# A change to a kernel

A Trainium2 kernel in Tile for eight cores. Each change is traced through the code before it is run; then its result is given, and at the end why.

## The inputs

From the reference program:

~~~python
D_MODEL = 1024
BATCH = 1
SEQ = 512
DEPTH = 2
DEC_BATCH = 1
DEC_SEQ = 512
PAST_LEN = 128
HEAD_DIM = 128
N_MEM = 256
MEM_HEADS = 4
MEM_WIDTH = MEM_HEADS * HEAD_DIM
DIL_GROUPS = ((128, 1), (512, 4), (2048, 16))
DIL_HEADS = 8
DIL_WIDTH = DIL_HEADS * HEAD_DIM
GLA_HEADS = 4
GLA_DK = D_MODEL // 2 // GLA_HEADS
GLA_DV = D_MODEL // GLA_HEADS
GLA_KW = GLA_HEADS * GLA_DK
GLA_VW = GLA_HEADS * GLA_DV
GLA_RANK = 16
GLA_TAU = 16.0
GLA_CHUNK = 64
BRANCH_A = DIL_WIDTH + MEM_WIDTH
BRANCH_B = GLA_VW + MEM_WIDTH
IN_A = 3 * len(DIL_GROUPS) * DIL_WIDTH + MEM_WIDTH + BRANCH_A
IN_B = 2 * GLA_KW + GLA_VW + 2 * GLA_RANK + MEM_WIDTH + BRANCH_B
N_A = (DEPTH + 1) // 2
N_B = DEPTH // 2
EPS = 1e-6
NEG = -1e30
kernel_name = 'hybrid_dilated_gla_memory_encoder'
F32 = jnp.float32
_drawn_inputs = setup_float32
def setup_float32(seed: int = 0) -> dict:
    key = jax.random.key(0)
    ks = jax.random.split(key, 24)
    def w(k, shape, fan_in):
        return jax.random.normal(k, shape, F32) * (fan_in ** -0.5)
    def gain(k, shape):
        return 1.0 + 0.02 * jax.random.normal(k, shape, F32)
    return {
        'x_prompt': jax.random.normal(ks[0], (BATCH, SEQ, D_MODEL), F32),
        'x_sample': jax.random.normal(ks[1], (DEC_BATCH, DEC_SEQ, D_MODEL), F32),
        'mem_prompt': jax.random.normal(ks[2], (BATCH, N_MEM, D_MODEL), F32),
        'mem_sample': jax.random.normal(ks[3], (DEC_BATCH, N_MEM, D_MODEL), F32),
        'a_ln': gain(ks[4], (N_A, D_MODEL)),
        'a_win': w(ks[5], (N_A, D_MODEL, IN_A), D_MODEL),
        'a_mln': gain(ks[6], (N_A, D_MODEL)),
        'a_wmem': w(ks[7], (N_A, D_MODEL, 2 * MEM_WIDTH), D_MODEL),
        'a_wout': w(ks[8], (N_A, BRANCH_A, D_MODEL), BRANCH_A),
        'b_ln': gain(ks[9], (N_B, D_MODEL)),
        'b_win': w(ks[10], (N_B, D_MODEL, IN_B), D_MODEL),
        'b_wg_f': w(ks[11], (N_B, GLA_RANK, GLA_KW), GLA_RANK),
        'b_bg_f': 0.1 * jax.random.normal(ks[12], (N_B, GLA_KW), F32),
        'b_wg_b': w(ks[13], (N_B, GLA_RANK, GLA_KW), GLA_RANK),
        'b_bg_b': 0.1 * jax.random.normal(ks[14], (N_B, GLA_KW), F32),
        'b_onorm': gain(ks[15], (N_B, GLA_DV)),
        'b_mln': gain(ks[16], (N_B, D_MODEL)),
        'b_wmem': w(ks[17], (N_B, D_MODEL, 2 * MEM_WIDTH), D_MODEL),
        'b_wout': w(ks[18], (N_B, BRANCH_B, D_MODEL), BRANCH_B),
        'lnf': gain(ks[19], (D_MODEL,)),
    }
def setup_float32(seed=0):
    import zlib
    import numpy as np
    out = dict(_drawn_inputs(seed))
    spreads = {}
    factors = {'a_ln': 8.0,
     'a_mln': 8.0,
     'b_ln': 3.149,
     'b_bg_f': 4.2,
     'b_bg_b': 11.96,
     'b_onorm': 55.752,
     'b_mln': 23.995,
     'lnf': 8.049}
    for name, (base, spread) in spreads.items():
        noise = np.random.default_rng([zlib.crc32(name.encode()), seed]).standard_normal(out[name].shape)
        drawn = base * np.exp(spread * noise) if base else spread * noise
        out[name] = __import__('jax').numpy.asarray(drawn.astype(out[name].dtype))
    for name, factor in factors.items():
        out[name] = (out[name] * factor).astype(out[name].dtype)
    return out
def setup_inputs():
    return {k: jnp.asarray(v).astype(jnp.bfloat16) for k, v in setup_float32(0).items()}
~~~

## The kernel

This version passes the check below. Parts that the changes do not touch are left out, as marked.

~~~python
import numpy as np
from concourse import bass, mybir
from concourse.libnrt import (
    PhysicalAddress,
    get_dma_mask_from_physical,
    logical_to_physical_core_id,
)
AF = mybir.ActivationFunctionType
OP = mybir.AluOpType
AX = mybir.AxisListType
ET = mybir.EngineType
F32 = mybir.dt.float32
F16 = mybir.dt.float16
BF16 = mybir.dt.bfloat16
D = 1024
EPS = 1e-6
INVS = 128.0 ** -0.5
def input_shard_spec():
    return {}
def _tables():
    u = np.arange(128)
    d1 = np.zeros((128, 4, 512), np.float32)
    for r in range(4):
        for rk in range(4):
            dl = np.abs(4 * (u[:, None] - u[None, :]) + (r - rk))
            d1[:, r, 128 * rk : 128 * rk + 128] = np.where(dl <= 64, dl, 1e30)
    dl = np.abs(u[:, None] - u[None, :])
    d2 = np.where(dl <= 64, dl, 1e30)
    d3 = np.where(dl % 4 == 0, dl // 4, 1e30)
    d23 = np.broadcast_to(np.concatenate([d2, d3], 1)[:, None, :], (128, 4, 256))
    dist = np.concatenate([d1, d23], 2).reshape(128, 3072).astype(np.float32)
    ident = np.eye(128, dtype=np.float32)
    mf = (u[:, None] <= u[None, :]).astype(np.float32)
# ... lines 34 to 40 stand in the diff
    base = arm.logical - me
    par = arm.node_id_4 & 1
    return me, [
# ... lines 44 to 50 left out
def _transfer(pd, mask, sem, src, dst):
    pa = PhysicalAddress.from_phys(pd)
    return bass.RemoteDMATransfer(
        dma_engine_mask=mask,
        srcs=[bass.Src(src)],
        dsts=[bass.Dst(dst, rid=pa.rid, pnc=pa.pnc, write_sem=sem)],
    )
CHIP = [list(range(8))]
def _group_send(tc, cc, sem, src_of, dst):
    for arm in tc.SwitchCoreId([ET.Pool], n=256):
        me, phys = _phys(arm)
        g0 = me - me % 4
        taken, tr = 0, []
        for j in range(4):
            m = _engines(phys[me], phys[g0 + j], taken, 4)
            taken |= m
            tr.append(_transfer(phys[g0 + j], m, sem.sem, src_of(j), dst(me % 4)))
        cc.remote_dma_fused(tr)
def kernel(tc, ins, outs):
    nc = tc.nc
    V, S, P, T = nc.vector, nc.scalar, nc.gpsimd, nc.tensor
    dist_np, ident_np, mf_np, slopes_np = _tables()
    import ml_dtypes
    dist_d = nc.inline_tensor(dist_np.astype(ml_dtypes.bfloat16), name="distc")
# ... lines 75 to 80 left out
    with ExitStack() as st:
        cp = st.enter_context(tc.sbuf_pool(name="const", bufs=1))
        wp = st.enter_context(tc.sbuf_pool(name="work", bufs=2))
        r1 = st.enter_context(tc.sbuf_pool(name="r1", bufs=1, reuse_waits="tile"))
        r2 = st.enter_context(tc.sbuf_pool(name="r2", bufs=1))
        K = 1024
        p_z = st.enter_context(tc.psum_pool(name="pz", bufs=2))
        p_s = st.enter_context(tc.psum_pool(name="ps", bufs=2))
        p_t = st.enter_context(tc.psum_pool(name="pt", bufs=1))
        p_o = st.enter_context(tc.psum_pool(name="po", bufs=1))
        def zp():
            return p_z.tile([128, 512], F32, name="zp")
        def zp16():
            return p_z.tile([128, 8, 128], F16, name="zp")
# ... lines 95 to 104 left out
        rr = nc.sync.snap(pid % 4)
        xt = r1.tile([128, 4, D], BF16, name="xt", offset=0)
        mt = cp.tile([128, 2, D], BF16, name="mt", tag="mt")
        xres = cp.tile([128, D], BF16, name="xres")
# ... lines 109 to 118 left out
        idb = cp.tile([128, 128], BF16, name="idb")
# ... lines 120 to 122 left out
        awin = wview(ins["a_win"][0])
        bwin = wview(ins["b_win"][0])
        wv = cp.tile([128, 8, 3, 256], BF16, name="wv", tag="wv")
# ... lines 126 to 128 left out
        wgm = cp.tile([128, 8, 128], BF16, name="wgm")
        def ld(out, in_):
            nc.sync.dma_start(out=out, in_=in_)
        wmem = {}
        def load_mem(nm):
            t = cp.tile([128, 8, 2, 128], BF16, name=f"w{nm}")
            v = wview(ins[nm][0])
            for c in range(2):
                ld(t[:, :, c, :], v[:, :, bass.ds(rr * 128 + 512 * c, 128)])
            wmem[nm] = t
        slope = cp.tile([128, 2], F32, name="slope")
        dist = cp.tile([128, 4, 768], BF16, name="dist", tag="dist")
        wblr = cp.tile([128, 8, 32], BF16, name="wblr")
        wbvg = cp.tile([128, 8, 512], BF16, name="wbvg")
        wbm = cp.tile([128, 8, 2, 128], BF16, name="wbm")
        wgate = cp.tile([32, 2, 128], BF16, name="wgate")
        P.memset(wgate[:], 0.0)
        bgb = cp.tile([128, 2], BF16, name="bgb")
        onb = cp.tile([128, 256], BF16, name="onb")
        lnfb = cp.tile([128, D], BF16, name="lnfb")
# ... lines 149 to 164 stand in the diff
                me, _ = _phys(arm)
                xs = ins["x_prompt" if me < 4 else "x_sample"][0]
                ms = ins["mem_prompt" if me < 4 else "mem_sample"][0]
                nc.sync.dma_start(out=mt[:], in_=ms.rearrange("(t p) d -> p t d", p=128))
                j = me % 4
                nc.sync.dma_start(out=xres[:], in_=xs[128 * j : 128 * j + 128, :])
            ld(wqm[:], awin[:, :, bass.ds(rr * 128 + 9216, 128)])
            load_mem("a_wmem")
            ld(wgm[:], awin[:, :, bass.ds(rr * 128 + 10752, 128)])
            load_mem("b_wmem")
            ld(wblr[:], bwin[:, :, 2048:2080])
            ld(wbvg[:, :, 0:256], bwin[:, :, bass.ds(rr * 256 + 1024, 256)])
            ld(wbvg[:, :, 256:512], bwin[:, :, bass.ds(rr * 256 + 2592, 256)])
            ld(wbm[:, :, 0, :], bwin[:, :, bass.ds(rr * 128 + 2080, 128)])
            ld(wbm[:, :, 1, :], bwin[:, :, bass.ds(rr * 128 + 2592 + 1024, 128)])
            for i, n in enumerate(("f", "b")):
                ld(
                    wgate[16 * i : 16 * i + 16, i, :],
                    ins["b_wg_" + n][0][:, bass.ds(rr * 128, 128)],
                )
                ld(
                    bgb[:, i : i + 1],
                    ins["b_bg_" + n][:, bass.ds(rr * 128, 128)].rearrange("a p -> p a"),
# ... lines 188 to 191 left out
            wbq = cp.tile([128, 8, 2, 128], BF16, name="wbq", tag="mt")
# ... lines 193 to 198 left out
        def evac(out, in_, scale=None, eng=None):
            flip[0] ^= 1
            if (flip[0] if eng is None else eng == "v"):
                if scale is None:
                    V.tensor_copy(out, in_)
                else:
                    V.tensor_scalar(out, in_, scale, None, OP.mult)
            else:
                if scale is None:
                    S.copy(out, in_)
                else:
                    S.activation(out, in_, AF.Copy, scale=scale)
        nhalf = cp.tile([128, 4], F32, name="nhalf")
        V.memset(nhalf[:], -0.5)
        sq_junk = cp.tile([128, D], BF16, name="sqj")
        sq_junk2 = cp.tile([128, D], BF16, name="sqj2", tag="h2s")
        def rstd_of(rs, ms):
            V.tensor_scalar(rs, ms, EPS, None, OP.add)
            P.tensor_tensor(rs, rs, nhalf[:, 0 : rs.shape[1]], OP.pow)
        def normed(x, i, nm, tag, eng):
            ss = cp.tile([128, 1], F32, name=f"ss{nm}{i}")
            rs = cp.tile([128, 1], F32, name=f"rs{nm}{i}")
            if eng == "s":
                S.activation(sq_junk[:], x[:, i, :], AF.Square, scale=1.0 / 32,
                             accum_out=ss[:])
            else:
                V.scalar_tensor_tensor(sq_junk2[:], x[:, i, :], 1.0 / 1024, x[:, i, :],
                                       OP.mult, OP.mult, accum_out=ss[:])
            rstd_of(rs[:], ss[:])
            t = cp.tile([128, 128, 8], F16, name=f"xh{nm}{i}", tag=tag)
            V.tensor_scalar(t[:], x[:, i, :].rearrange("t (p k) -> t p k", k=8), rs[:],
                            None, OP.mult)
            return t
        def gain_mul(out, ps, gi, k0, k1):
            V.tensor_tensor(
                out, ps, gf[:, gi, k0:k1].unsqueeze(2).to_broadcast([128, k1 - k0, 128]),
                OP.mult)
        hT = r2.tile([128, 8, 512], F16, name="hT", offset=0)
        def x_T():
            wps = zp()
            for i in range(11):
# ... lines 240 to 245 stand in the diff
            def rstd(r):
                rstd_of(rs[r][:], ss[r][:])
            def scale(r):
# ... lines 249 to 255 stand in the diff
                o = slice(128 * r, 128 * r + 128)
                gain_mul(hT[:, 0:5, o], ps[r][0][:, 0:5, :], 0, 0, 5)
                for k in range(5, 8):
                    S.activation(hT[:, k, o], ps[r][1][:, k, :], AF.Copy,
                                 scale=gf[:, 0, k : k + 1])
            with tc.manual_schedule(engines={ET.DVE, ET.Activation, ET.Pool}):
                for r in range(3):
                    S.activation(sq_junk[:], xt[:, r, :], AF.Square, scale=1.0 / 32,
                                 accum_out=ss[r][:])
# ... lines 265 to 285 stand in the diff
        def mem_gain(l, w):
            P.tensor_tensor(
                wmg[l][:].rearrange("p k c e -> p k (c e)"), w[:].rearrange("p k c e -> p k (c e)"),
                gf[:, 2 * l + 1, :].unsqueeze(2).to_broadcast([128, 8, 256]), OP.mult)
# ... lines 290 to 292 left out
        def mem_T(i):
            t = mh[i]
            ps = zp16()
            for k in range(8):
                T.transpose(ps[:, k, :], t[:, :, k], id16[:])
            S.copy(hmT[:, :, 128 * i : 128 * i + 128], ps[:])
        grow = cp.tile([128, D], BF16, name="grow")
        ld(grow[:], ins["b_ln"][0:1, :].to_broadcast([128, D]))
        def projT(w_of_k, n_out, rhs_of_k):
            ps = zp()
            for k in range(8):
                T.matmul(ps[0:n_out, :], w_of_k(k), rhs_of_k(k), start=k == 0, stop=k == 7)
# ... lines 305 to 319 stand in the diff
        def proj_qk(hh, i):
            ps = projT(
                lambda k: wqk[:, i, k, 128 * hh : 128 * hh + 128], 128,
# ... lines 323 to 329 stand in the diff
            th = wp.tile([128, 512], F32, name="th")
            S.activation(th[:], ps[:], AF.Tanh, scale=0.5)
            sg = cp.tile([128, 512], F32, name=nm, tag=nm)
            V.scalar_tensor_tensor(sg[:], th[:], 1.0, ps[:], OP.add, OP.mult)
            return sg
        hTk = lambda k: hT[:, k, :]
        prs = {}
        def d1(hh, r):
            sl = slice(128 * r, 128 * r + 128)
            sc = p_s.tile([128, 1024], F32, name="sc")
            T.matmul(sc[:, 0:512], qk[hh, 0][:, sl], qk[hh, 1][:], start=True, stop=True)
            for i in range(2):
                o = 512 + 128 * i
# ... lines 343 to 355 stand in the diff
            prs[hh, r] = pr
        ptt = {}
        def d2(hh, r):
            pr = prs[hh, r]
            pt = p_t.tile([128, 1024], F16, name="pt")
            for b in range(6):
                T.transpose(pt[:, 128 * b : 128 * b + 128], pr[:, 128 * b : 128 * b + 128],
                            id16[:])
            pts = wp.tile([128, 768], F16, name="pts")
            evac(pts[:], pt[:, 0:768], eng="s")
            ptt[hh, r] = pts
        def d3(hh, r, sg, dst):
            sl = slice(128 * r, 128 * r + 128)
            pts = ptt[hh, r]
            ov = p_o.tile([128, 512], F32, name="ov")
            hs = slice(128 * hh, 128 * hh + 128)
            vs = [vA[:, rk, 0, hs] for rk in range(4)] + [vA[:, r, 1, hs], vA[:, r, 2, hs]]
            for b in range(6):
                T.matmul(ov[:, 0:128], vs[b], pts[:, 128 * b : 128 * b + 128],
                         start=b == 0, stop=b == 5)
            V.tensor_tensor(
                dst[:, :, r::4],
                ov[:, 0:128].rearrange("p (j x) -> p j x", j=4),
                sg[:, sl].rearrange("p (j x) -> p j x", j=4), OP.mult,
            )
        def mem_kv(l):
            w = wmg[l]
            ps = zp()
            for k in range(8):
                T.matmul(ps[:, 0:256], w[:, k, 0, :], hmT[:, k, :], start=k == 0,
                         stop=k == 7)
            kT = cp.tile([128, 256], F16, name=f"kT{l}")
            evac(kT[:], ps[:, 0:256])
            ps = zp()
            for t in range(2):
                for k in range(8):
                    T.matmul(ps[:, 128 * t : 128 * t + 128],
                             hmT[:, k, 128 * t : 128 * t + 128], w[:, k, 1, :],
                             start=k == 0, stop=k == 7)
# ... lines 395 to 401 stand in the diff
                         kT[:], start=True, stop=True)
# ... lines 403 to 419 stand in the diff
                for t in range(2):
                    T.transpose(pt[:, 128 * (4 * t + i) : 128 * (4 * t + i) + 128],
                                pr[:, i, 128 * t : 128 * t + 128], id16[:])
            pts = wp.tile([128, 1024], F16, name="ptsm", bufs=1)
            evac(pts[:], pt[:], eng="s")
            return pts
        def m3(pts, vm, emit):
            ov = p_o.tile([128, 512], F32, name="ov")
            for t in range(2):
                T.matmul(ov[:], vm[:, t, :], pts[:, 512 * t : 512 * t + 512], start=t == 0,
                         stop=t == 1)
            emit(ov)
        def send(src_of, out, slot, nm):
            with tc.collective(replica_groups=CHIP, shared_outs=[out[:]], sems=1,
                               stream=nm) as cc:
                _group_send(tc, cc, cc.sems[0], src_of, slot)
                cc.wait_inc(cc.sems[0], 16, acquire=[out[:]])
        def emit_a(ov):
            for r in range(4):
                V.tensor_tensor(
                    yb[2][:, :, r::4],
                    ov[:, 128 * r : 128 * r + 128].rearrange("p (j x) -> p j x", j=4),
                    sgm[:, 128 * r : 128 * r + 128].rearrange("p (j x) -> p j x", j=4),
                    OP.mult,
                )
        hs = [slice(0, 512), slice(512, 1024)]
        def nodep(later, first):
            for x in later:
                tc.declare_no_dep(x.ins, first.ins, reason="they use different PSUM banks")
        def out_res(res_id, res):
            xo = p_s.tile([128, 1024], F32, name="sc")
# ... lines 451 to 462 stand in the diff
                               stop=n == len(blocks) - 1)
# ... lines 464 to 546 stand in the diff
            kt = r1.tile([128, 2, 4, 4, 128], BF16, name="kt", offset=0)
            i0 = P.memset(kt[:], 0.0)
            tc.add_manual_dep(
# ... lines 550 to 552 left out
            xh2 = cp.tile([128, 128, 8], F16, name="xh2", tag="dist")
            xgv = xg[:].rearrange("t (p k) -> t p k", k=8)
            V.tensor_scalar(xh2[:, 0:80, :], xgv[:, 0:80, :], rs2[:], None, OP.mult)
            S.activation(xh2[:, 80:128, :], xgv[:, 80:128, :], AF.Copy, scale=rs2[:])
            h2s = cp.tile([128, 8, 128], F16, name="h2s", tag="h2s")
            psa, psb = zp16(), zp16()
            for k in range(8):
                T.transpose((psa if k < 5 else psb)[:, k, :], xh2[:, :, k], id16[:])
            V.tensor_copy(h2s[:, 0:5, :], psa[:, 0:5, :])
            S.copy(h2s[:, 5:8, :], psb[:, 5:8, :])
            h2T = cp.tile([128, 4, 8, 128], F16, name="h2T", tag="wv")
            send(lambda j: h2s[:], h2T, lambda m: h2T[:, m, :, :], "h")
            x2 = cp.tile([128, D], F32, name="x2", tag="wg")
            x2a = V.tensor_copy(x2[:, 0:512], xo[:, 0:512])
            x2b = S.copy(x2[:, 512:1024], xo[:, 512:1024])
# ... lines 568 to 575 stand in the diff
            qmB = cp.tile([128, 512], F16, name="qmB", tag="qk02")
            lrT = cp.tile([32, 512], F16, name="lrT", tag="qk04")
            ab = r1.tile([128, 2, 512], F32, name="ab", offset=8 * K)
            mn = r1.tile([128, 2, 512], F32, name="mn", offset=12 * K)
            sgo = r1.tile([128, 4, 256], F32, name="sgo", offset=16 * K)
# ... lines 581 to 585 left out
            ek = cp.tile([128, 2, 512], F32, name="ek", tag="dist")
            qt = cp.tile([128, 2, 512], BF16, name="qt", tag="sg1")
            k0 = cp.tile([128, 2, 512], F32, name="k0", tag="vA")
            qin = cp.tile([128, 2, 384], BF16, name="qin")
            kin = cp.tile([128, 2, 384], BF16, name="kin")
# ... lines 591 to 597 stand in the diff
            yrM = cp.tile([128, 4, 128], BF16, name="yrM", tag="yr0")
            ybG = cp.tile([128, 4, 2, 128], BF16, name="ybG", tag="wqm")
            yrG = cp.tile([128, 4, 2, 128], BF16, name="yrG", tag="yrG")
            sso = cp.tile([128, 4], F32, name="ssg")
            rso = cp.tile([128, 4], F32, name="rsg")
            yg = cp.tile([128, 4, 256], BF16, name="yg", tag="h2s")
            P.memset(Pb[:, 0:1], 0.0)
            V.tensor_scalar(onf[:], onb[:], 0.5, None, OP.mult)
# ... lines 606 to 614 left out
            dcy = lambda d: tab[:, d, 88:90]
# ... lines 616 to 633 left out
            def exps(d):
                S.activation(ek[:, d, :], ex[:, d, :], AF.Exp, scale=-1.0 / 16)
                S.activation(eq[:, d, :], ex[:, d, :], AF.Exp, scale=1.0 / 16)
                S.activation(tab[:, d, :], tab[:, d, :], AF.Exp, scale=1.0 / 16)
            k0v = k0[:].rearrange("p d (c s i) -> p d c s i", s=4, i=32)
            def kt_mul(d, a):
                s0, s1 = (0, a + 1) if d == 0 else (a, 4)
                (P if s1 - s0 == 1 else V).tensor_tensor(
                    kt[:, d, a, :, 32 * s0 : 32 * s1].rearrange("p c (s i) -> p c s i", i=32),
                    k0v[:, d, :, s0:s1, :],
                    F4(d)[:, :, a, s0:s1].unsqueeze(3).to_broadcast([128, 4, s1 - s0, 32]), OP.mult)
            s12 = lambda ap: ap.unsqueeze(2).to_broadcast([128, 12, 32])
            def decayed(d):
                qs, ks = (slice(128, 512), slice(0, 384)) if d == 0 else (slice(0, 384), slice(128, 512))
                V.tensor_tensor(k0[:, d, :], ek[:, d, :], kB[:], OP.mult)
                V.tensor_tensor(qt[:, d, :], eq[:, d, :], qB[:], OP.mult)
                V.tensor_tensor(s32(kin[:, d, :]), s32(k0[:, d, ks]), s12(gk(d)), OP.mult)
                for a in (0, 1, 2, 3) if d == 0 else (3, 0, 1, 2):
                    kt_mul(d, a)
                P.tensor_tensor(s32(qin[:, d, :]), s32(qt[:, d, qs]), s12(gq(d)), OP.mult)
            def kin_T(d):
                pt = p_t.tile([128, 1024], BF16, name="pt")
# ... lines 656 to 690 stand in the diff
                      (att[:, 1, 128 * c : 128 * c + 128], vB[:, c, :])]
                if c > 0:
                    mm.append((qin[:, 0, 128 * (c - 1) : 128 * c], Sb[:, 0, c - 1, :]))
                if c < 3:
# ... lines 695 to 714 stand in the diff
                V.tensor_tensor(ybM[:], ov[:].rearrange("p (j t) -> p j t", j=4),
                                sgmb[:].rearrange("p (j t) -> p j t", j=4), OP.mult)
# ... lines 717 to 730 stand in the diff
                habs(0)
                hmin(1)
                S.activation(ab[:, 0, :], ab[:, 0, :], AF.Exp, scale=-1.0)
# ... lines 734 to 781 stand in the diff
            ob = cp.tile([128, D], BF16, name="ob", tag="sg0")
            fin = r2.tile([128, 8, D], BF16, name="fin", offset=0)
            xl = cp.tile([128, D], F32, name="xl", tag="wa_wmem")
            rs3, _ = out_late(xo, [(yrG[:, s, b, :], 2 * s + b) for s in range(4) for b in range(2)],
                              wob, lnfb, xl, "b")
            V.tensor_scalar(ob[:, 0:512], xl[:, 0:512], rs3[:], None, OP.mult)
            S.activation(ob[:, 512:1024], xl[:, 512:1024], AF.Copy, scale=rs3[:])
        with tc.collective(replica_groups=CHIP, shared_outs=[fin[:]], sems=4,
                           stream="f") as cc:
            sem = [cc.sems[0:2], cc.sems[2:4]]
            for arm in tc.SwitchCoreId([ET.Pool], n=256):
# ... lines 793 to 797 left out
                for h in range(2):
                    hs = slice(512 * h, 512 * h + 512)
                    if me:
                        cc.remote_dma_fused([_transfer(phys[0], m, sem[me // 4][h].sem,
                                                       ob[:, hs], fin[:, me, hs])])
# ... lines 803 to 808 left out
        for arm in tc.SwitchCoreId([ET.SP], n=256):
            me, _ = _phys(arm)
            if me == 0:
                nc.sync.dma_start(out=outs[0][0, 0:128, :], in_=ob[:])
                for h in range(2):
                    hs = slice(512 * h, 512 * h + 512)
# ... lines 815 to 819 left out
~~~

## The check

Each version is built for the chip and then run in the instruction-level simulator with its race detector on. The run must end, and the outputs must be finite and agree with the reference within bounds. A version can fail by a data race, a semaphore race, a deadlock, NaN or inf, wrong values, a read of memory that it has not written, or a refusal by the build. The simulator fills memory that was never written with NaN and refuses most reads of bytes that still belong to an earlier tile. Tile gives a tile its slot at its first write; tiles of one tag take their slots in the order in which the code first writes them, while other ready work may be reordered; a deadlock over slots is found when the kernel is built.

## Change 1, to the kernel above

~~~diff
--- before.py
+++ after.py
@@ -34,7 +34,7 @@
     slopes = np.zeros((4, 128, 2), np.float32)
     for r in range(4):
         for hh in range(2):
-            slopes[r, :, hh] = -(2.0 ** -(2 * r + hh + 1))
+            slopes[r, :, hh] = 2.0 ** -(2 * r + hh + 1)
     return dist, ident, mf, slopes
 def _phys(arm):
     me = arm.logical % 8
@@ -149,16 +149,16 @@
         mk = cp.tile([128, 2, 128], F32, name="mk")
         with tc.manual_schedule(engines={ET.SP}):
             for g in range(3):
+                ld(wv[:, :, g, :], awin[:, :, bass.ds(rr * 256 + ((3 * g + 2) * 1024), 256)])
+            for g in range(3):
                 for c in range(2):
                     ld(
                         wqk[:, 2 * g + c, :, :],
                         awin[:, :, bass.ds(rr * 256 + ((3 * g + c) * 1024), 256)],
                     )
             ld(slope[:], slope_d[bass.ds(rr, 1), :, :].rearrange("a p h -> p (a h)"))
+            ld(dist[:], dist_d.rearrange("p (r c) -> p r c", r=4))
             ld(wg[:], awin[:, :, bass.ds(rr * 256 + 9728, 256)])
-            for g in range(3):
-                ld(wv[:, :, g, :], awin[:, :, bass.ds(rr * 256 + ((3 * g + 2) * 1024), 256)])
-            ld(dist[:], dist_d.rearrange("p (r c) -> p r c", r=4))
             for i, n in enumerate(("a_mln", "b_ln", "b_mln")):
                 ld(gsb[:, i + 1, :], gain(n))
             for arm in tc.SwitchCoreId([ET.SP], n=256):
@@ -240,6 +240,7 @@
                 T.matmul(wps[:], wz[:, 0:128], wz[:], start=True, stop=True)
             ss = [cp.tile([128, 1], F32, name=f"ssx{r}") for r in range(4)]
             rs = [cp.tile([128, 1], F32, name=f"rsx{r}") for r in range(4)]
+            ss3 = cp.tile([128, 1], F32, name="ssx3b")
             xh = [r1.tile([128, 128, 8], F16, name=f"xhx{r}", offset=(8 + 2 * r) * K)
                   for r in range(4)]
             ps = {}
@@ -249,7 +250,7 @@
                 V.tensor_scalar(xh[r][:], xt[:, r, :].rearrange("t (p k) -> t p k", k=8),
                                 rs[r][:], None, OP.mult)
             def tr(r):
-                ps[r] = (zp16(), p_t.tile([128, 8, 128], F16, name="pt"))
+                ps[r] = (zp16(), (p_t, p_o)[r % 2].tile([128, 8, 128], F16, name=("pt", "ov")[r % 2]))
                 for k in range(8):
                     T.transpose(ps[r][k > 4][:, k, :], xh[r][:, :, k], id16[:])
             def out(r):
@@ -265,21 +266,24 @@
                 rstd(0)
                 scale(0)
                 tr(0)
-                V.scalar_tensor_tensor(sq_junk2[:], xt[:, 3, :], 1.0 / 1024, xt[:, 3, :],
-                                       OP.mult, OP.mult, accum_out=ss[3][:])
                 rstd(1)
-                rstd(3)
+                V.scalar_tensor_tensor(sq_junk2[:, 0:512], xt[:, 3, 0:512], 1.0 / 1024, xt[:, 3, 0:512],
+                                       OP.mult, OP.mult, accum_out=ss3[:])
+                S.activation(sq_junk[:, 512:1024], xt[:, 3, 512:1024], AF.Square, scale=1.0 / 32,
+                             accum_out=ss[3][:])
                 scale(1)
                 tr(1)
+                rstd(2)
                 out(0)
-                rstd(2)
+                V.tensor_scalar(rs[3][:], ss[3][:], ss3[:], EPS, OP.add, OP.add)
+                P.tensor_tensor(rs[3][:], rs[3][:], nhalf[:, 0:1], OP.pow)
+                scale(2)
+                tr(2)
+                out(1)
                 scale(3)
-                out(1)
-                scale(2)
                 tr(3)
+                out(2)
                 out(3)
-                tr(2)
-                out(2)
         hmT = r2.tile([128, 8, 256], F16, name="hmT", offset=8 * K)
         wmg = [cp.tile([128, 8, 2, 128], F16, name="wmga"),
                r2.tile([128, 8, 2, 128], F16, name="wmgb", offset=12 * K)]
@@ -305,15 +309,16 @@
             return ps
         vA = cp.tile([128, 4, 3, 256], F16, name="vA", tag="vA")
         def proj_v(r):
+            ps = p_s.tile([128, 1024], F32, name="sc")
             for a, b in ((0, 2), (2, 3)):
-                n = (b - a) * 256
-                ps = zp()
                 for k in range(8):
                     T.matmul(
-                        ps[:, 0:n], hT[:, k, 128 * r : 128 * r + 128],
+                        ps[:, 256 * a : 256 * b], hT[:, k, 128 * r : 128 * r + 128],
                         wv[:, k, a:b, :], start=k == 0, stop=k == 7,
                     )
-                evac(vA[:, r, a:b, :], ps[:, 0:n].rearrange("p (g c) -> p g c", c=256), eng="s")
+            evac(vA[:, r, :, :], ps[:, 0:768].rearrange("p (g c) -> p g c", c=256), eng="s")
+        def dist_scale(f):
+            P.tensor_scalar(dist[:], dist[:], f, None, OP.mult)
         yb = [cp.tile([128, 4, 128], BF16, name=f"yb{i}", tag=f"yb{i}") for i in range(3)]
         yr = [cp.tile([128, 4, 128], BF16, name=f"yr{i}", tag=f"yr{i}") for i in range(3)]
         qk = {}
@@ -323,7 +328,7 @@
                 lambda k: hT[:, k, :],
             )
             t = cp.tile([128, 512], F16, name=f"qk{hh}{i}", tag=f"qk{hh}{i}")
-            evac(t[:], ps[:], INVS if i % 2 == 0 else None)
+            evac(t[:], ps[:], -INVS if i % 2 == 0 else None)
             qk[hh, i] = t
         def silu_gate(w_of_k, rhs, nm):
             ps = projT(w_of_k, 128, rhs)
@@ -343,13 +348,12 @@
                 T.matmul(sc[:, o : o + 128], qk[hh, 2 + 2 * i][:, sl],
                          qk[hh, 3 + 2 * i][:, sl], start=True, stop=True)
             sb = wp.tile([128, 768], F32, name="sb")
-            V.scalar_tensor_tensor(sb[:], dist[:, r, :], slope[:, hh : hh + 1],
-                                   sc[:, 0:768], OP.mult, OP.add)
             nm = wp.tile([128, 1], F32, name="nm", bufs=4)
-            V.tensor_reduce(nm[:], sb[:], AX.X, OP.max, negate=True)
+            V.tensor_tensor_reduce(sb[:], dist[:, r, :], sc[:, 0:768], 1.0, 3e38, OP.add, OP.min,
+                                   nm[:])
             pr = wp.tile([128, 768], F16, name="pr")
             L = wp.tile([128, 1], F32, name="L", bufs=4)
-            S.activation(pr[:], sb[:], AF.Exp, bias=nm[:], accum_out=L[:])
+            S.activation(pr[:], sb[:], AF.Exp, bias=nm[:], scale=-1.0, accum_out=L[:])
             rl = wp.tile([128, 1], F32, name="rl", bufs=4)
             V.reciprocal(rl[:], L[:])
             V.tensor_scalar(pr[:], pr[:], rl[:], 0.5, OP.mult, OP.mult)
@@ -395,7 +399,7 @@
             vm = cp.tile([128, 2, 128], F16, name=f"vm{l}")
             evac(vm[:], ps[:, 0:256].rearrange("p (t e) -> p t e", t=2))
             return kT, vm
-        def m1(qT, kT):
+        def m1_mm(qT, kT):
             sc = p_s.tile([128, 1024], F32, name="sc")
             for i in range(4):
                 T.matmul(sc[:, 256 * i : 256 * i + 256], qT[:, 128 * i : 128 * i + 128],
@@ -403,17 +407,23 @@
             nm = wp.tile([128, 4], F32, name="nmm")
             V.tensor_reduce(nm[:], sc[:].rearrange("p (i m) -> p i m", i=4), AX.X, OP.max,
                             negate=True)
+            return sc, nm
+        def m1_exp(sc, nm):
             pr = wp.tile([128, 4, 256], F16, name="prm", bufs=1)
             L = wp.tile([128, 4], F32, name="Lm")
             for i in range(4):
                 S.activation(pr[:, i, :], sc[:, 256 * i : 256 * i + 256], AF.Exp,
                              bias=nm[:, i : i + 1], accum_out=L[:, i : i + 1])
+            return pr, L
+        def m1_norm(pr, L):
             rl = wp.tile([128, 4], F32, name="rlm")
             V.reciprocal(rl[:], L[:])
             for i in range(4):
-                V.tensor_scalar(pr[:, i, :], pr[:, i, :], rl[:, i : i + 1], 0.5, OP.mult,
+                P.tensor_scalar(pr[:, i, :], pr[:, i, :], rl[:, i : i + 1], 0.5, OP.mult,
                                 OP.mult)
             return pr
+        def m1(qT, kT):
+            return m1_norm(*m1_exp(*m1_mm(qT, kT)))
         def m2(pr):
             pt = p_t.tile([128, 1024], F16, name="pt")
             for i in range(4):
@@ -451,12 +461,13 @@
             for h in hs:
                 T.matmul(xo[:, h], res_id, res[:, h], start=True, stop=False)
             return xo
-        def out_early(xo, blocks, wo):
-            for h in hs:
+        def out_early(xo, blocks, wo, halves=(0, 1)):
+            for h in halves:
                 for l, row in blocks:
-                    T.matmul(xo[:, h], l, wo[:, row, h], start=False, stop=False)
+                    T.matmul(xo[:, hs[h]], l, wo[:, row, hs[h]], start=False, stop=False)
         def out_late(xo, blocks, wo, grow, xg, nm):
             ss = cp.tile([128, 2], F32, name=f"sso{nm}")
+            rs = cp.tile([128, 1], F32, name=f"rso{nm}")
             done = []
             for i, h in enumerate(hs):
                 mm = [T.matmul(xo[:, h], l, wo[:, row, h], start=False,
@@ -464,83 +475,88 @@
                       for n, (l, row) in enumerate(blocks)]
                 sq = S.activation(sq_junk[:, h], xo[:, h], AF.Square, scale=1.0 / 32,
                                   accum_out=ss[:, i : i + 1])
+                if i:
+                    V.tensor_scalar(rs[:], ss[:, 0:1], ss[:, 1:2], EPS, OP.add, OP.add)
+                    pw = P.tensor_tensor(rs[:], rs[:], nhalf[:, 0:1], OP.pow)
                 gm = V.tensor_tensor(xg[:, h], xo[:, h], grow[:, h], OP.mult)
                 for x in done:
                     nodep(mm + [sq, gm], x)
                 done = [sq, gm]
-            rs = cp.tile([128, 1], F32, name=f"rso{nm}")
-            V.tensor_scalar(rs[:], ss[:, 0:1], ss[:, 1:2], EPS, OP.add, OP.add)
-            return rs, P.tensor_tensor(rs[:], rs[:], nhalf[:, 0:1], OP.pow)
+            return rs, pw
         sg = [None, None]
         with tc.manual_schedule(engines={ET.PE}):
             x_T()
             woa = r1.tile([128, 12, D], BF16, name="woa", offset=0)
             ld(woa[:], ins["a_wout"][0].rearrange("(b p) n -> p b n", p=128))
+            proj_v(0)
+            proj_v(1)
             for i in range(6):
                 proj_qk(0, i)
+            dist_scale(slope[:, 0:1])
             sg[0] = silu_gate(lambda k: wg[:, k, 0:128], hTk, "sg0")
             h0 = lambda r: d3(0, r, sg[0], yb[0])
             h1 = lambda r: d3(1, r, sg[1], yb[1])
             ysend = lambda i: send(lambda j: yb[i][:, j, :], yr[i], lambda m: yr[i][:, m, :],
                                    f"y{i}")
-            proj_v(0)
             d1(0, 0)
-            proj_v(1)
+            proj_v(2)
             d1(0, 1)
-            proj_v(2)
+            proj_v(3)
             d2(0, 0)
-            proj_v(3)
-            h0(0)
-            d1(0, 2)
-            d2(0, 1)
             mem_norm(0)
             mem_norm(1)
             mem_gain(0, wmem["a_wmem"])
-            mem_gain(1, wmem["b_wmem"])
+            d1(0, 2)
             proj_qk(1, 0)
-            h0(1)
+            h0(0)
+            d2(0, 1)
             d1(0, 3)
             proj_qk(1, 1)
+            h0(1)
             d2(0, 2)
+            dist_scale(0.5)
+            mem_gain(1, wmem["b_wmem"])
+            mem_T(0)
             proj_qk(1, 2)
             h0(2)
             d2(0, 3)
-            mem_T(0)
-            proj_qk(1, 3)
-            h0(3)
-            ysend(0)
-            proj_qk(1, 4)
             mem_T(1)
-            proj_qk(1, 5)
-            kT_a, vm_a = mem_kv(0)
-            d1(1, 0)
             ps = projT(lambda k: wqm[:, k, :], 128, hTk)
             qmA = cp.tile([128, 512], F16, name="qmA")
             evac(qmA[:], ps[:], INVS)
+            h0(3)
+            ysend(0)
+            kT_a, vm_a = mem_kv(0)
+            proj_qk(1, 3)
+            prm = m1(qmA, kT_a)
+            proj_qk(1, 4)
+            proj_qk(1, 5)
+            ptm = m2(prm)
+            d1(1, 0)
+            sgm = silu_gate(lambda k: wgm[:, k, :], hTk, "sgm")
             d1(1, 1)
+            m3(ptm, vm_a, emit_a)
+            ysend(2)
             sg[1] = silu_gate(lambda k: wg[:, k, 128:256], hTk, "sg1")
             d2(1, 0)
-            prm = m1(qmA, kT_a)
-            sgm = silu_gate(lambda k: wgm[:, k, :], hTk, "sgm")
+            d1(1, 2)
             h1(0)
-            d1(1, 2)
             d2(1, 1)
-            kT_b, vm_b = mem_kv(1)
+            d1(1, 3)
             h1(1)
-            ptm = m2(prm)
-            d1(1, 3)
+            xo = out_res(idb[:], xres)
+            e0 = [(yr[0][:, s, :], 2 * s) for s in range(4)]
+            e2 = [(yr[2][:, s, :], 8 + s) for s in range(4)]
             d2(1, 2)
-            m3(ptm, vm_a, emit_a)
-            ysend(2)
+            out_early(xo, e0, woa, (0,))
             h1(2)
-            xo = out_res(idb[:], xres)
-            out_early(xo, [(yr[0][:, s, :], 2 * s) for s in range(4)], woa)
             d2(1, 3)
+            out_early(xo, e0, woa, (1,))
             h1(3)
             ysend(1)
             wob = cp.tile([128, 12, D], BF16, name="wob", tag="wqk")
             ld(wob[:], ins["b_wout"][0].rearrange("(b p) n -> p b n", p=128))
-            out_early(xo, [(yr[2][:, s, :], 8 + s) for s in range(4)], woa)
+            out_early(xo, e2, woa)
             xg = cp.tile([128, D], F32, name="xg", tag="wa_wmem")
             rs2, rs2_i = out_late(xo, [(yr[1][:, s, :], 2 * s + 1) for s in range(4)], woa, grow,
                                   xg, "a")
@@ -568,8 +584,9 @@
             nodep([x2b], x2a)
             h2k = lambda k: h2T[:, :, k, :]
             xo = out_res(id32[:], x2)
+            kT_b, vm_b = mem_kv(1)
             wps = zp()
-            for i in range(8):
+            for i in range(4):
                 T.matmul(wps[:], wz[:, 0:128], wz[:], start=True, stop=True)
             qB = cp.tile([128, 512], BF16, name="qB", tag="qk00")
             kB = cp.tile([128, 512], BF16, name="kB", tag="qk01")
@@ -591,7 +608,7 @@
             kc = cp.tile([128, 2, 3, 128], BF16, name="kc")
             vB = cp.tile([128, 4, 256], BF16, name="vB")
             Sb = cp.tile([128, 2, 3, 256], BF16, name="Sb")
-            Sf = cp.tile([128, 2, 2, 256], F32, name="Sf", tag="wmga")
+            Sf = cp.tile([128, 2, 256], F32, name="Sf", tag="wmga")
             att = cp.tile([128, 2, 512], BF16, name="att", tag="sgm")
             onf = cp.tile([128, 256], F32, name="onf", tag="qk03")
             ybM = cp.tile([128, 4, 128], BF16, name="ybM", tag="yb0")
@@ -656,35 +673,36 @@
                 for c in range(3):
                     T.transpose(pt[:, 128 * c : 128 * c + 128], kin[:, d, 128 * c : 128 * c + 128], idb[:])
                 S.copy(kc[:, d, :, :], pt[:, 0:384].rearrange("p (c i) -> p c i", c=3))
-            def val_gate(c):
+            def val_mm(c):
                 ps = zp()
                 for k in range(8):
                     T.matmul(ps[:], h2T[:, c, k, :], wbvg[:, k, :], start=k == 0, stop=k == 7)
+                th = wp.tile([128, 512], F32, name="th")
                 S.copy(vB[:, c, :], ps[:, 0:256])
-                th = wp.tile([128, 512], F32, name="th")
                 S.activation(th[:, 0:256], ps[:, 256:512], AF.Tanh, scale=0.5)
+                return c, ps, th
+            def val_gate(c, ps, th):
                 V.scalar_tensor_tensor(sgo[:, c, :], th[:, 0:256], 1.0, ps[:, 256:512], OP.add, OP.mult)
                 P.tensor_tensor(sgo[:, c, :], sgo[:, c, :], onf[:], OP.mult)
-            def state(d, step):
+            def state_mm(ps, o, d, step):
                 c = step if d == 0 else 2 - step
-                ps = zp()
-                T.matmul(ps[:, 0:256], kc[:, d, c, :], vB[:, c + d, :], start=True, stop=True)
-                if step == 0:
-                    V.tensor_copy(Sf[:, d, step % 2, :], ps[:, 0:256])
-                else:
-                    i = step - 1 if d == 0 else 2 - step
-                    V.scalar_tensor_tensor(Sf[:, d, step % 2, :], Sf[:, d, 1 - step % 2, :], dcy(d)[:, i : i + 1],
-                                           ps[:, 0:256], OP.mult, OP.add)
-                S.copy(Sb[:, d, step, :], Sf[:, d, step % 2, :])
-            def intra(d):
-                sc = p_o.tile([128, 512], F32, name="ov")
+                T.matmul(ps[:, o : o + 256], kc[:, d, c, :], vB[:, c + d, :], start=True, stop=True)
+                return ps[:, o : o + 256]
+            def state_add(out, old, d, step, new):
+                i = step - 1 if d == 0 else 2 - step
+                V.scalar_tensor_tensor(out, old, dcy(d)[:, i : i + 1], new, OP.mult, OP.add)
+            scs = {}
+            def intra_mm(d):
+                sc = scs[d] = p_o.tile([128, 512], F32, name="ov")
                 for c in range(4):
                     for a in range(4):
                         o = 128 * c + 32 * a
                         T.matmul(sc[:, o : o + 32], kt[:, d, a, c, :], qt[:, d, o : o + 32],
                                  start=True, stop=True)
+            def intra_mask(d):
                 V.tensor_tensor(
-                    att[:, d, :].rearrange("p (c i) -> p c i", c=4), sc[:].rearrange("p (c i) -> p c i", c=4),
+                    att[:, d, :].rearrange("p (c i) -> p c i", c=4),
+                    scs[d][:].rearrange("p (c i) -> p c i", c=4),
                     mk[:, d, :].unsqueeze(1).to_broadcast([128, 4, 128]), OP.mult)
             def chunk_out(og, i, c):
                 mm = [(att[:, 0, 128 * c : 128 * c + 128], vB[:, c, :]),
@@ -695,20 +713,22 @@
                     mm.append((qin[:, 1, 128 * c : 128 * c + 128], Sb[:, 1, 2 - c, :]))
                 for n, (l, r_) in enumerate(mm):
                     T.matmul(og[:, 256 * i : 256 * i + 256], l, r_, start=n == 0, stop=n == len(mm) - 1)
+            dg = cp.tile([128, 4, 128], BF16, name="dg")
             def pair_norm(og, p):
                 for i in range(2):
                     S.activation(sq_junk[:, 0:256], og[:, 256 * i : 256 * i + 256], AF.Square,
                                  scale=1.0 / 16, accum_out=sso[:, 2 * p + i : 2 * p + i + 1])
                 rstd_of(rso[:, 2 * p : 2 * p + 2], sso[:, 2 * p : 2 * p + 2])
-            def pair_gate(og, p, cs):
+            def pair_gate(og, cs):
                 for i, c in enumerate(cs):
-                    V.scalar_tensor_tensor(yg[:, c, :], og[:, 256 * i : 256 * i + 256],
-                                           rso[:, 2 * p + i : 2 * p + i + 1], sgo[:, c, :], OP.mult, OP.mult)
+                    V.tensor_tensor(yg[:, c, :], og[:, 256 * i : 256 * i + 256], sgo[:, c, :], OP.mult)
             def pair_T(p, cs):
-                pt = (p_t, p_o)[p].tile([128, 2, 2, 128], BF16, name=("pt", "ov")[p])
+                pt = (p_t, p_o)[p].tile([128, 2, 2, 128], F32, name=("pt", "ov")[p])
                 for i, c in enumerate(cs):
+                    V.tensor_scalar(dg[:, c, :], idb[:], rso[:, 2 * p + i : 2 * p + i + 1], None, OP.mult)
                     for b in range(2):
-                        T.transpose(pt[:, i, b, :], yg[:, c, 128 * b : 128 * b + 128], idb[:])
+                        T.matmul(pt[:, i, b, :], yg[:, c, 128 * b : 128 * b + 128], dg[:, c, :],
+                                 start=True, stop=True)
                 st = cs[1] - cs[0]
                 (S.copy if p == 0 else V.tensor_copy)(ybG[:, cs[0] : cs[1] + 1 : st, :, :], pt[:])
             def emit_b(ov):
@@ -717,14 +737,14 @@
             with tc.manual_schedule(engines={ET.DVE, ET.Activation, ET.Pool}):
                 ps = projT(lambda k: wblr[:, k, :], 32, h2k)
                 V.tensor_copy(lrT[:], ps[0:32, :])
-                kps = zp()
-                kmm = lambda a, b: [T.matmul(kps[:], wbq[:, k, 1, :], h2k(k), start=k == 0, stop=k == 7)
+                mps = zp()
+                mmm = lambda a, b: [T.matmul(mps[:], wbm[:, k, 0, :], h2k(k), start=k == 0, stop=k == 7)
                                     for k in range(a, b)]
-                kmm(0, 4)
+                mmm(0, 4)
                 lg = [p_o.tile([128, 512], F32, name="ov"), p_t.tile([128, 512], F32, name="pt")]
                 for d in range(2):
                     T.matmul(lg[d][:], wgate[:, d, :], lrT[:], start=True, stop=True)
-                kmm(4, 8)
+                mmm(4, 8)
                 habs = lambda d: S.activation(ab[:, d, :], lg[d][:], AF.Abs, bias=bgf[:, d : d + 1])
                 hmin = lambda d: V.tensor_scalar(mn[:, d, :], lg[d][:], bgf[:, d : d + 1], 0.0, OP.add,
                                                  OP.min)
@@ -734,48 +754,69 @@
                 hmin(0)
                 habs(1)
                 S.activation(ab[:, 1, :], ab[:, 1, :], AF.Exp, scale=-1.0)
-                evac(kB[:], kps[:], eng="v")
+                evac(qmB[:], mps[:], INVS, eng="v")
                 for d in range(2):
                     S.activation(ab[:, d, :], ab[:, d, :], AF.Ln, bias=1.0)
+                kps = zp()
+                kmm = lambda a, b: [T.matmul(kps[:], wbq[:, k, 1, :], h2k(k), start=k == 0, stop=k == 7)
+                                    for k in range(a, b)]
+                kmm(0, 3)
+                sm = m1_mm(qmB, kT_b)
+                kmm(3, 8)
+                evac(kB[:], kps[:], eng="s")
                 ps = projT(lambda k: wbq[:, k, 0, :], 128, h2k)
-                evac(qB[:], ps[:], INVS, eng="s")
                 V.tensor_tensor_scan(Pf[:], mn[:, 0, :], ab[:, 0, :], 0.0, OP.add, OP.subtract)
                 refs(0)
                 exps(0)
+                evac(qB[:], ps[:], INVS, eng="s")
                 V.tensor_tensor_scan(Pb[:, 1:513], mn[:, 1, :], ab[:, 1, :], 0.0, OP.add, OP.subtract)
                 refs(1)
-                ps = projT(lambda k: wbm[:, k, 0, :], 128, h2k)
-                evac(qmB[:], ps[:], INVS, eng="s")
                 exps(1)
                 decayed(0)
-                val_gate(0)
-                prm = m1(qmB, kT_b)
+                prm = m1_exp(*sm)
+                vg0 = val_mm(0)
+                vg3 = val_mm(3)
+                prm = m1_norm(*prm)
+                kin_T(0)
+                val_gate(*vg0)
+                decayed(1)
+                intra_mm(0)
                 sgmb = silu_gate(lambda k: wbm[:, k, 1, :], h2k, "sgmb")
-                decayed(1)
-                val_gate(3)
-                kin_T(0)
-                intra(0)
-                val_gate(1)
+                val_gate(*vg3)
+                intra_mask(0)
+                vg1 = val_mm(1)
                 kin_T(1)
-                state(0, 0)
-                state(1, 0)
+                intra_mm(1)
+                val_gate(*vg1)
                 ptm = m2(prm)
-                val_gate(2)
-                state(0, 1)
+                vg2 = val_mm(2)
+                intra_mask(1)
+                pz = p_s.tile([128, 1024], F32, name="sc")
+                s00 = state_mm(pz, 0, 0, 0)
+                s01 = state_mm(pz, 256, 0, 1)
+                s10 = state_mm(pz, 512, 1, 0)
+                s11 = state_mm(pz, 768, 1, 1)
+                pw = p_t.tile([128, 512], F32, name="pt")
+                s02 = state_mm(pw, 0, 0, 2)
+                s12 = state_mm(pw, 256, 1, 2)
+                S.copy(Sb[:, :, 0, :], pz[:].rearrange("p (d s v) -> p d s v", d=2, s=2)[:, :, 0, :])
+                state_add(Sf[:, 0, :], s00, 0, 1, s01)
+                state_add(Sf[:, 1, :], s10, 1, 1, s11)
+                S.copy(Sb[:, :, 1, :], Sf[:])
+                state_add(Sb[:, 0, 2, :], Sf[:, 0, :], 0, 2, s02)
+                state_add(Sb[:, 1, 2, :], Sf[:, 1, :], 1, 2, s12)
+                val_gate(*vg2)
                 m3(ptm, vm_b, emit_b)
                 send(lambda j: ybM[:, j, :], yrM, lambda m: yrM[:, m, :], "ym")
-                intra(1)
-                state(1, 1)
-                state(0, 2)
-                state(1, 2)
                 og = [zp(), zp()]
                 pairs = ((1, 2), (0, 3))
                 for p in range(2):
                     for i, c in enumerate(pairs[p]):
                         chunk_out(og[p], i, c)
+                for p in range(2):
                     pair_norm(og[p], p)
+                    pair_gate(og[p], pairs[p])
                 for p in range(2):
-                    pair_gate(og[p], p, pairs[p])
                     pair_T(p, pairs[p])
                 send(lambda j: ybG[:, j, :, :], yrG, lambda m: yrG[:, m, :, :], "yg")
             out_early(xo, [(yrM[:, s, :], 8 + s) for s in range(4)], wob)
~~~

### Trace

1. Hunks in order.
- Slope table: sign flipped to positive.
- SP loads: `wv` moves first, `dist` moves before `wg`.
- `x_T`: new `ss3`; transposes alternate `p_t`/`p_o`; row 3's square is split over V and S; tail reordered.
- `proj_v`: one two-bank `p_s` tile; new `dist_scale` on Pool.
- `proj_qk`: `-INVS`. `d1`: `tensor_tensor_reduce` with min, Exp with `scale=-1.0`.
- `m1` in three parts, its scaling on Pool.
- `out_early` by halves; `out_late` computes `rs` earlier.
- Main order changed; `mem_kv(1)` moves after the second `out_res`.
- `Sf` loses a dimension; `state` becomes `state_mm` and `state_add`; intra, norm, gate and transpose are split; new `dg`.

2. Sign algebra. Does the softmax still hold? Query tiles i = 0, 2, 4 are scaled by `-INVS`, so `sc` = -s. `dist_scale(slope[:, 0:1])` makes `dist` 2^-(2r+1)·distance, and `sb` = slope·distance - s. `nm` is min(sb); Exp sees -sb + nm = (s - slope·distance) - max. Masked entries stay about 1e30 or 1e26 and give 0. Head 1 needs 2^-(2r+2), exactly half, and `dist_scale(0.5)` stands after `d1(0, 3)` and before `d1(1, 0)`. Powers of two are exact in bf16. `qmA` keeps `INVS` and uses `m1`, which kept max. `d1`'s V instruction has one SBUF and one PSUM tensor. The algebra agrees.

3. `x_T` slots. `wps` takes one `pz` slot, tr(0) the other, tr(1) the first, tr(2) and tr(3) follow. tr(0) uses `pt`, tr(1) `ov`, tr(2) `pt`, tr(3) `ov`. tr(2) needs out(0), emitted earlier; tr(3) needs out(1), emitted earlier. Row 3: V gives the sum over columns 0:512 divided by 1024, S the sum over 512:1024 with (1/32)² = 1/1024, and `V.tensor_scalar(rs[3][:], ss[3][:], ss3[:], EPS, OP.add, OP.add)` joins them before `pow` and scale(3). Both halves are written first. No cycle appears.

4. `proj_v`: columns 0:512 lie in bank 0 of the tile, 512:768 in bank 1, so the groups do not share a bank. All four `proj_v` precede `h0(0)`, which reads every `vA[:, rk]`. The `p_s` order is v0, v1, d1(0,0), v2, d1(0,1), v3, d1(0,2), d1(0,3), m1, four d1(1,·), `xo`; each earlier tile is evacuated by earlier work.

5. `pr` has two slots. d1(0,2) follows d2(0,0); d1(0,3) follows d2(0,1); d1(1,2) follows d2(1,0); d1(1,3) follows d2(1,1). Every reuse finds its last reader earlier on PE. `pts` is read by the h call before the second reuse. That closes the slot question here.

6. Memory branch. `mem_T(0)`, `mem_T(1)` precede `mem_kv(0)`; `mem_gain(1)` precedes `mem_kv(1)`. The late `mem_kv(1)` reads `hmT` (r2 at 8K to 12K) and `wmgb` (12K to 16K); `fin` covers 0 to 16K but is created later. The definitions of `eq`, `ex` and `tab` are left out. `m1_norm` on Pool touches `pr` and `rl`, both SBUF, so no PSUM operand reaches Pool.

7. `out_late`: `pw` is set in the i = 1 trip and returned, after both columns of `ss` are written. The `nodep` lists name only instructions of different halves, hence different banks.

8. Manual section, `pz`: lr, mps, kps, q, vg0, vg3, sgmb, vg1, vg2, og0, og1. vg0 needs kps's S copy; sgmb needs `val_gate(*vg0)` on V, emitted before it; vg1 needs `val_gate(*vg3)`, emitted before; vg2 needs sgmb's V multiply; og needs `val_gate(*vg1)` and `val_gate(*vg2)`, both emitted before. `th` has two slots with the same order: th0, th3, silu, th1, th2. Each is freed by an earlier V instruction.

9. `p_t`: lg[1], kin_T(0), kin_T(1), m2, `pw`, pair_T(0). `p_o`: lg[0], intra 0, intra 1, m3, pair_T(1). intra_mm(1) waits for `intra_mask(0)`, earlier on V. `p_s`: `xo` holds one slot; `sm`'s tile is freed by `m1_exp`, and `pz` then takes it. No deadlock is seen.

10. State indices. d=0 uses c = 0, 1, 2 with `vB` 0, 1, 2; d=1 uses c = 2, 1, 0 with `vB` 3, 2, 1. All are written by vg2's S copy. `S.copy(Sb[:, :, 0, :], ...)` picks columns 0:256 and 512:768, which are s00 and s10. Two `start=True` groups share a bank, but the second clears only bits and nothing accumulates.

11. Are `state_add`'s operands legal? Its instruction is `V.scalar_tensor_tensor(out, old, dcy(d)[:, i : i + 1], new, OP.mult, OP.add)`. The first call is `state_add(Sf[:, 0, :], s00, 0, 1, s01)`. `state_mm` returns `ps[:, o : o + 256]`, with `ps` = `pz` from `p_s`, a PSUM pool. Both `old` and `new` are therefore PSUM tensors. The Trainium skill, "PSUM — Partial Sum Buffer", states that a VectorE instruction may take at most one tensor input from PSUM, and that with two trn2 reads the second as zeros with no error. Neither is the exempt pointer scalar; `dcy` is. The old code copied step 0 into `Sf` first, so its `old` was SBUF.

12. Follow the values. `Sf[:, 0]` becomes decay·s00 + 0 in place of decay·s00 + s01; `Sf[:, 1]` becomes decay·s10. `S.copy(Sb[:, :, 1, :], Sf[:])` carries them on, and the step-2 adds take `Sf` from SBUF and `s02`/`s12` from PSUM, legal but built on the wrong `Sf`. `chunk_out` for c = 2 and 3 reads `Sb[:, 0, 1]` and `Sb[:, 0, 2]`; c = 1 and 0 read the backward pair. A whole chunk's kᵀv term is missing from every one of the four chunks' outputs, finite before the gated norm.

13. Remaining places. `pair_T` computes yg.T @ diag(rso), which moves the row scale correctly; its F32 tile is 2 KiB, one bank. `dg` adds 1 KiB and the total cannot be formed. `pair_gate` has one PSUM input.

14. Weighing: the slot orders close and the rewritten algebra is right. The certain fault on every schedule is the pair of step-1 `state_add` calls with two PSUM tensors. By the stated behaviour the second is read as zeros silently, so the forecast is finite wrong values. A refusal by a builder check on those operands is the next likeliest outcome, but no printed line shows one.

Verdict before the run: it gives wrong values (chance of passing: 14 in 100).

### Result

The version was refused by the build.

~~~text
AssertionError: scalar_tensor_tensor: in0 and in1 cannot both be in PSUM; an instruction reads at most one non-scalar input from PSUM (copy one to SBUF first)
~~~

## Trying a fix

Step 11 found it: `in0` and `in1` are `s00` and `s01`, slices of `pz`; the call with `s10` and `s11` repeats the slip. The first state of both directions needs an fp32 copy in `Sf`. No other printed vector instruction takes two PSUM tensors.

~~~diff
--- before.py
+++ after.py
@@ -801,6 +801,7 @@
                 s12 = state_mm(pw, 256, 1, 2)
                 S.copy(Sb[:, :, 0, :], pz[:].rearrange("p (d s v) -> p d s v", d=2, s=2)[:, :, 0, :])
-                state_add(Sf[:, 0, :], s00, 0, 1, s01)
-                state_add(Sf[:, 1, :], s10, 1, 1, s11)
+                V.tensor_copy(Sf[:], pz[:].rearrange("p (d s v) -> p d s v", d=2, s=2)[:, :, 0, :])
+                state_add(Sf[:, 0, :], Sf[:, 0, :], 0, 1, s01)
+                state_add(Sf[:, 1, :], Sf[:, 1, :], 1, 1, s11)
                 S.copy(Sb[:, :, 1, :], Sf[:])
                 state_add(Sb[:, 0, 2, :], Sf[:, 0, :], 0, 2, s02)
~~~

The copy fills both rows of `Sf` with `s00` and `s10`, and each step-1 add then has one SBUF and one PSUM tensor. The adds work in place, element on element, and keep fp32. No tile or slot is added, and the copy waits only for matmuls and a scalar copy issued earlier. The remaining risk is a second fault that the refusal hid, such as the SBUF total with `dg` or a late deadlock. Chance of passing: 72 in 100.

The patched version passed the check.

The run confirms that the patched version builds and agrees with the reference; it was not run on a chip. The patch cures the fault for the check, since neither step-1 add has two PSUM tensors any more. It keeps the grouped state matmuls and the smaller `Sf`. It gives up reading `s00` and `s10` straight from PSUM in the step-1 adds, and adds one vector copy. The printed code shows no other place to mend.

## Why change 1 failed

A VectorE instruction may take at most one tensor input from PSUM, and the builder asserts this for `scalar_tensor_tensor` when the call is traced; the Trainium skill's PSUM page states the same limit. Before change 1, `V.tensor_copy(Sf[:, d, step % 2, :], ps[:, 0:256])` put the first state in SBUF, so the later adds read one PSUM tensor each.

On a chip. The build refuses this version, so no program exists and nothing reaches a chip.

The trace in hindsight. Step 11 found the operands. The error lies in step 14, which ranked silent wrong values above a refusal because "no printed line shows" a builder check. Step 12 took what the PSUM page says of the instruction once it executes, which step 11 had cited rightly, and treated that as the outcome here. The operands' memory spaces are fixed when the call is traced, so a refusal by the builder comes before any value exists; step 14 should have weighed that.

Step 2 also gives a wrong figure: the smallest slope is 2^-8, so masked entries lie between about 4e27 and 5e29, and none falls to 1e26. They still give 0, so its conclusion stands.

To carry over. When a change passes a PSUM slice into a VectorE instruction with two tensor inputs, count the PSUM tensor inputs of each call, leaving out pointer scalars. If there are two, forecast a refusal by the build before any wrong value.
